# A change to a kernel

A Trainium2 kernel in raw Bass. Each change is traced through the code before it is run; then its result is given, and at the end why.

## The inputs

From the reference program:

~~~python
D_MODEL = 2048
BATCH = 1
SEQ = 256
DEPTH = 2
CHUNK = 64
N_MIXERS = 2
POOL_WINDOWS = (2, 4, 8, 16)
N_POOL_GROUPS = len(POOL_WINDOWS)
POOL_GROUP_DIM = D_MODEL // N_POOL_GROUPS
HGRN_EXPAND = 128
HGRN_HEADS = D_MODEL // HGRN_EXPAND
HGRN_DK = HGRN_EXPAND
HGRN_DV = D_MODEL // HGRN_HEADS
D_FF = -(-8 * D_MODEL // (3 * 256)) * 256
N_MOD = 6
EPS = 1e-6
kernel_name = 'hybrid_pool_hgrn2_adaln_trunk'
_drawn_inputs = setup_inputs
def setup_inputs(seed: int = 0) -> dict:
    key = jax.random.key(seed)
    ks = jax.random.split(key, 16)
    n_pool = (DEPTH + 1) // 2
    n_hgrn = DEPTH // 2
    D, G = D_MODEL, POOL_GROUP_DIM
    nrm = jax.random.normal
    f32 = jnp.float32
    return {
        'x': nrm(ks[0], (BATCH, SEQ, D), f32),
        'c': nrm(ks[1], (BATCH, D), f32),
        'norm_mix_gain': 1.0 + 0.02 * nrm(ks[2], (DEPTH, D), f32),
        'norm_ffn_gain': 1.0 + 0.02 * nrm(ks[3], (DEPTH, D), f32),
        'w_ada': 0.5 * D ** -0.5 * nrm(ks[4], (DEPTH, D, N_MOD * D), f32),
        'b_ada': 0.02 * nrm(ks[5], (DEPTH, N_MOD * D), f32),
        'pool_w': G ** -0.5 * nrm(ks[6], (n_pool, N_POOL_GROUPS, G, G), f32),
        'pool_scale': 1.0 + 0.02 * nrm(ks[7], (n_pool, D), f32),
        'hgrn_w_in': D ** -0.5 * nrm(ks[8], (n_hgrn, D, 4 * D), f32),
        'hgrn_w_out': D ** -0.5 * nrm(ks[9], (n_hgrn, D, D), f32),
        'hgrn_norm_gain': 1.0 + 0.02 * nrm(ks[10], (n_hgrn, D), f32),
        'hgrn_lb': 1.0 + 0.1 * nrm(ks[11], (DEPTH, D), f32),
        'w_ffn_in': D ** -0.5 * nrm(ks[12], (DEPTH, D, 2 * D_FF), f32),
        'w_ffn_out': D_FF ** -0.5 * nrm(ks[13], (DEPTH, D_FF, D), f32),
        'final_gain': 1.0 + 0.02 * nrm(ks[14], (D,), f32),
    }
def setup_inputs(seed=0):
    import zlib
    import numpy as np
    out = dict(_drawn_inputs(seed))
    spreads = {}
    factors = {'norm_mix_gain': 5.737,
     'norm_ffn_gain': 6.68,
     'pool_scale': 8.0,
     'hgrn_norm_gain': 8.0,
     'hgrn_lb': 3.54,
     'final_gain': 2.781}
    for name, (base, spread) in spreads.items():
        noise = np.random.default_rng([zlib.crc32(name.encode()), seed]).standard_normal(out[name].shape)
        drawn = base * np.exp(spread * noise) if base else spread * noise
        out[name] = __import__('jax').numpy.asarray(drawn.astype(out[name].dtype))
    for name, factor in factors.items():
        out[name] = (out[name] * factor).astype(out[name].dtype)
    return out
~~~

## The kernel

This version passes the check below. Parts that the changes do not touch are left out, as marked.

~~~python
from contextlib import ExitStack
import numpy as np
import concourse.bass as bass
from concourse import mybir
F32 = mybir.dt.float32
F32R = mybir.dt.float32r
BF16 = mybir.dt.bfloat16
ALU = mybir.AluOpType
ACT = mybir.ActivationFunctionType
AXX = mybir.AxisListType.X
P = 128
CH = 512
EPS = 1e-6
WINDOWS = (2, 4, 8, 16)
# ... lines 15 to 20 left out
    def get(self, name):
        return self.n.get(name, 0)
    def tick(self, name, k=1):
        self.n[name] = self.get(name) + k
def due(step, n, first, last):
    return [k for k in range(n) if first + k * (last - first + 1) // n == step]
def build(nc, x, c, norm_mix_gain, norm_ffn_gain, w_ada, b_ada, pool_w, pool_scale, hgrn_w_in,
          hgrn_w_out, hgrn_norm_gain, hgrn_lb, w_ffn_in, w_ffn_out, final_gain, out):
    D = x.shape[2]
    TB = x.shape[1] // P
    S = TB * P
    KD = D // P
    NCH = D // CH
    F = w_ffn_out.shape[1]
    KF = F // P
    NF = F // CH
    HG = CH // P
    HALF = KD // 2
    NL = 3 + len(LEVELS)
    UW = 2 * CH
# ... lines 41 to 48 stand in the diff
    TURN = 5
    HID = TURN + 8
    UPD = 16
    SUM = 3
    LA, LD = 7, 5
    TURN_F, TURN_Q, SELF = 24, 34, 37
    LEVEL = [[40 + 5 * j for j in range(NL - 2)]] * (NCH - 1) + [[40, 43, 46, 52, 55, 61, 64, 70]]
    TURN_OUT = [49, 58, 67]
    OUTPUT = [79] * (NCH - 1) + [74]
    SPAN_G = 4 * KD
    WUPDATE = [34, 39, 55]
    WFIRST = (NCH - 1) * HG
    C_A = NCH
    C_B = C_A + 2 * NA
# ... lines 63 to 71 left out
    A0, B0, H0, W0, IN1, OUT1 = (START[n] for n in (C_A, C_B, C_H, C_WOUT, C_IN1, C_OUT1))
    OUT0 = START[C_OUT0]
    FEATURES_B = A0 + 118
    SH_M, SC_M, G_M, SH_F, SC_F, G_F = range(6)
    HEAD = [(0, SH_M, 0), (0, SC_M, 0), (0, SH_M, 1), (0, SC_M, 1), (0, G_M, 0), (0, G_M, 1), (0, SH_F, 0), (0, SC_F, 0)]
    BEHIND = [((0, SH_F, 1), A0 + 2, A0 + 50, None), ((0, SC_F, 1), A0 + 56, A0 + 106, A0 + 116),
              ((0, G_F, 0), A0 + 118, A0 + 172, None), ((1, SH_M, 0), A0 + 180, A0 + 234, None),
              ((1, SH_M, 1), A0 + 242, A0 + 296, None), ((1, SC_M, 0), A0 + 304, OUT0 + 6, None),
              ((1, SC_M, 1), OUT0 + 14, OUT0 + 68, None), ((0, G_F, 1), OUT0 + 76, OUT0 + 132, OUT0 + 144),
              ((1, SH_F, 0), H0 + 20, H0 + 62, None), ((1, SH_F, 1), H0 + 68, H0 + 110, None),
              ((1, SC_F, 0), H0 + 116, H0 + 158, None), ((1, SC_F, 1), H0 + 164, H0 + 204, None),
              ((1, G_M, 0), H0 + 210, H0 + 246, None), ((1, G_M, 1), H0 + 254, W0 + 32, W0 + 47),
              ((1, G_F, 0), OUT1 - 116, OUT1 - 60, None), ((1, G_F, 1), OUT1 + 46, OUT1 + 84, OUT1 + 110)]
    UNITS = HEAD + [b[0] for b in BEHIND]
# ... lines 86 to 93 stand in the diff
    with ctx:
        def sb(name, shape, dt=F32, where=ctx):
            return where.enter_context(nc.sbuf_tensor(name, shape, dt))
        def sem(name):
            return ctx.enter_context(nc.semaphore(name))
        ones = sb("ones", [P, P])
        cols = sb("cols", [P, P])
        cond = sb("cond", [P, KD])
        mod = sb("mod", [P, 2, 2 * KD])
        gain = sb("gain", [P, KD])
        zero = sb("zero", [P, KD])
        lower = sb("lower", [P, KD])
        upper = sb("upper", [P, KD])
        ssq = sb("ssq", [P, TB, NCH])
# ... lines 108 to 114 stand in the diff
        h_hi = sb("h_hi", [P, KD, S], F32R)
        h_lo = sb("h_lo", [P, KD, S], F32R)
        raw = sb("raw", [P, RAW, 2, CH])
        w_hi = sb("w_hi", [P, SPL, 2, CH], F32R)
        w_lo = sb("w_lo", [P, SPL, 2, CH], F32R)
        ada = sb("ada", [P, ADA, UW])
        acc = sb("acc", [P, UW])
        feat = sb("feat", [P, 2, 2, S])
        gate = sb("gate", [P, 2, CH])
        tok = sb("tok", [P, TB, CH])
        with ExitStack() as pooling:
            pscale = sb("pscale", [P, NCH, CH], where=pooling)
            cond_rows = sb("cond_rows", [P, PE_FOLDS, P], where=pooling)
            padded = sb("padded", [P, HG, PAD + S], where=pooling)
            win = [sb(f"win{i}", [P, HG, PAD + S], where=pooling) for i in range(2)]
            diff = sb("diff", [P, HG, S], where=pooling)
            edge = sb("edge", [P, HG, PAD], where=pooling)
# ... lines 132 to 137 stand in the diff
        with ExitStack() as hgrn:
            fT = sb("fT", [P, HG, S], where=hgrn)
            kT = sb("kT", [P, HG, S], where=hgrn)
            bT = sb("bT", [P, HG, S], where=hgrn)
            qT = sb("qT", [P, HG, S], where=hgrn)
            dec = sb("dec", [P, 2, HG, S], where=hgrn)
            kdec = sb("kdec", [P, 2, HG, S], where=hgrn)
            qdec = sb("qdec", [P, 2, HG, P], where=hgrn)
            sdiag = sb("sdiag", [P, HG, TB, P], where=hgrn)
            scross = sb("scross", [P, HG, P], where=hgrn)
            smask = sb("smask", [P, HG * TB, P // 2], where=hgrn)
            vt = sb("vt", [P, TB, CH], where=hgrn)
            sg = sb("sg", [P, TB, CH], where=hgrn)
            og = sb("og", [P, TB, D], where=hgrn)
            keep = sb("keep", [P, HG * S], BF16, where=hgrn)
            masks = sb("masks", [P, len(LEVELS), P // 2], where=hgrn)
# ... lines 154 to 157 left out
        def bank_use(half, i, what, j=0):
            order = ["f", "q", "s"] + [("l", k) for k in range(NL - 2) if k % 2 == half]
            if i == NCH - 1:
                order = ["f", "q", "s"]
                steps = [(at, ("l", k)) for k, at in enumerate(LEVEL[i]) if k % 2 == half]
                steps += [(at, ("t", k)) for k, at in enumerate(TURN_OUT)]
                order += [x for _, x in sorted(steps)]
            order += ["o", ("t", NCH - 1)]
            return USES_BEFORE[half] + i * (4 + (NL - 2) // 2) + order.index((what, j) if what in "lt" else what) + 1
        USES_BEFORE = (1 + 3 * NCH + NF, 3 * NCH + NF)
        sq = fT[:, :, :].rearrange("p a s -> p (a s)").rearrange("p (t n) -> p t n", t=TB)
        feat_acc = feat[:, :, :, :].rearrange("p a b s -> p (a b s)")
        fgain = ada[:, 0:2].rearrange("p a n -> p (a n)")
        prod = [ctx.enter_context(nc.psum_tensor(f"prod{i}", [P, TB, CH], F32)) for i in range(2)]
        small = [ctx.enter_context(nc.psum_tensor(f"small{i}", [P, CH], F32)) for i in range(2)]
# ... lines 173 to 180 stand in the diff
        pscale_loaded = sem("pscale_loaded")
        rows_ready = sem("rows_ready")
        fgain_loaded = sem("fgain_loaded")
        stored = sem("stored")
        consts = sem("consts")
        hgrn_consts = sem("hgrn_consts")
        w_used = sem("w_used")
        unit_reduced = sem("unit_reduced")
        small_full = [sem(f"small_full{i}") for i in range(2)]
        hi_ready = sem("hi_ready")
        unit_taken = sem("unit_taken")
        cond_ready = sem("cond_ready")
        lb_exp = sem("lb_exp")
        squared = sem("squared")
        rstd_ready = sem("rstd_ready")
        table_ready = sem("table_ready")
# ... lines 197 to 203 left out
        unit_summed = sem("unit_summed")
# ... lines 205 to 218 left out
        fT_ready = sem("fT_ready")
        b_ready = sem("b_ready")
        arg_ready = sem("arg_ready")
        qk_ready = sem("qk_ready")
        s_masked = sem("s_masked")
        s_ready = sem("s_ready")
        ovar_step = sem("ovar_step")
        ovar_ready = sem("ovar_ready")
        og_ready = sem("og_ready")
        y_ready = sem("y_ready")
        prod_free = [sem(f"prod_free{i}") for i in range(2)]
        small_free = [sem(f"small_free{i}") for i in range(2)]
        def evacuated(eng, chunk):
# ... lines 232 to 237 stand in the diff
            return u - 1 if u < len(HEAD) else max(u, len(HEAD) - 1) if u > len(HEAD) else len(HEAD) - 1
        block = ctx.enter_context(nc.Block())
        @block.sync
        def _(sp):
            t = Tally()
            def load_w(src):
                n = t.get("raw")
                slot = n % RAW
                if n >= RAW:
                    sp.wait_ge(lo_ready, n - RAW + 1)
                sp.dma_start(raw[:, slot], src.rearrange("(a p) n -> p a n", p=P)).then_inc(raw_loaded[slot], 16)
                t.tick("raw")
            def load_ada():
                u, k = t.get("ada") // KD, t.get("ada") % KD
# ... lines 252 to 267 stand in the diff
                    load_ada()
            def load_chunk(src, at, first, n, loaded=0):
                for s in range(n):
                    if s % 2 == 0 and s >= loaded:
                        k = first + s
                        load_w(src[k * P:(k + 2) * P, at:at + CH])
                    for span in SPAN.values():
                        for _ in due(t.get("step"), KD, *span):
                            load_ada()
                    t.tick("step")
            at = 0
            for src in (c, norm_mix_gain, norm_ffn_gain, hgrn_norm_gain, hgrn_lb):
                n = src.shape[0] * KD
                sp.dma_start(rows[at:at + n, :], src.rearrange("l (k p) -> (l k) p", p=P)).then_inc(params_loaded, 16)
                at += n
            load_unit()
            for tb in range(TB):
                sp.dma_start(xs[:, tb], x[0, tb * P:(tb + 1) * P, :]).then_inc(x_loaded, 16)
# ... lines 286 to 293 left out
            sp.dma_start(pscale[:, :, :].rearrange("p a n -> p (a n)"),
# ... lines 295 to 314 left out
                load_chunk(hgrn_w_in[0], i * CH + 3 * D, 0, KD)
                if i + 1 < NCH:
                    load_chunk(hgrn_w_in[0], i * CH + (D + CH), 0, KD)
                    load_chunk(hgrn_w_in[0], i * CH + CH, 0, KD)
            for first, n in ((0, WFIRST), (WFIRST, HG)):
                for half in range(2):
                    load_chunk(hgrn_w_out[0], half * CH, first, n)
            for n in range(2, NCH):
                load_chunk(hgrn_w_out[0], n * CH, 0, KD)
            for j in range(NF):
                for o in range(2):
                    load_chunk(w_ffn_in[1], o * F + j * CH, 0, KD)
            for n in range(NCH):
# ... lines 328 to 334 stand in the diff
                sp.dma_start(out[0, tb * P:(tb + 1) * P, :], xs[:, tb]).then_inc(stored, 16)
            sp.wait_ge(stored, 16 * TB)
        N_CONSTS = 4 + PAD + 1
        N_HGRN_CONSTS = 4 + 2 * len(LEVELS)
        @block.gpsimd
        def _(pool):
            pool.memset(ident[:, :], 0.0).then_inc(consts, 1)
            pool.memset(ones[:, :], 1.0).then_inc(consts, 1)
            pool.memset(zero[:, :], 0.0).then_inc(consts, 1)
            pool.memset(padded[:, :, 0:PAD], 0.0).then_inc(consts, 1)
            for n in range(PAD):
                pool.memset(inv[:, n:n + 1], 1.0 / (n + 1)).then_inc(consts, 1)
            pool.wait_ge(consts, 4 + PAD)
# ... lines 348 to 365 left out
        def _(pe):
# ... lines 367 to 370 left out
            def filled(ins, n):
                ins.then_inc(small_full[n], 1)
                t.tick(f"small{n}")
            def segment(chunk, hi, lo, first, n, after=None, before=None, begin=True, end=True):
# ... lines 375 to 377 left out
                for s in range(n):
                    if before is not None:
                        before(s)
                    g, k = t.get("step"), first + s
                    slot = g // 2 % SPL
                    wh, wl = w_hi[:, slot, g % 2], w_lo[:, slot, g % 2]
                    if g % 2 == 0:
                        pe.wait_ge(lo_ready, g // 2 + 1)
                    for tb in range(TB):
# ... lines 387 to 390 left out
                        mm = pe.matmul(o, lo[:, k, ts], wh, start=False, stop=(end and s == n - 1))
                    if g % 2:
                        mm.then_inc(w_used, 1)
                    t.tick("step")
                    if after is not None:
                        after(s)
                    for u, (_, last) in SPAN.items():
                        if g == last + SUM:
                            reduce_unit(u)
            def product(hi, lo, first=0, after=None, before=None):
                chunk = t.get("chunk")
                segment(chunk, hi, lo, first, STEPS[chunk], after, before)
                t.tick("chunk")
            def h_product(after=None, before=None, first=0):
                product(h_hi, h_lo, first, after, before)
            def multiply_loads(u):
# ... lines 407 to 428 stand in the diff
                    bank(half)
                    for j in range(2):
                        for tb in range(TB):
                            o = (j * TB + tb) * P
                            mm = pe.transpose(small[half][:, o:o + P], block_of(tb, 2 * half + j), ident[:, :])
                    filled(mm, half)
            def turn_tok():
                turn(lambda tb, b: tok[:, tb, b * P:(b + 1) * P])
            def turn_normalised():
                t.tick("tok")
                pe.wait_ge(tok_ready, t.get("tok"))
                turn_tok()
            def turn_hidden(chunk_at):
                evacuated(pe, chunk_at)
                turn_tok()
            def features(k):
                if k == 0:
                    turn_normalised()
                if k % HG == 0 and k // HG + 1 < NCH:
                    turn_normalised()
                if k % 2 == 0:
                    t.tick("h")
                    pe.wait_ge(h_ready, t.get("h"))
# ... lines 452 to 464 stand in the diff
                t.tick("h", 2)
                pe.wait_ge(h_ready, t.get("h"))
                h_product(first=n * HG)
            multiply_loads(4)
            pool_product(0)
            pool_product(1)
            reduce_unit(4)
            multiply_loads(5)
            pool_product(2)
# ... lines 474 to 481 stand in the diff
                if s % 2 == 0:
                    t.tick("h")
                    pe.wait_ge(h_ready, t.get("h"))
            def second_features(_):
                if t.get("step") - 1 in (FEATURES_B + 2, FEATURES_B + 10):
                    turn_normalised()
            for c2 in range(2 * NA):
                h_product(second_features, None if c2 else first_half)
            def second_half(s):
                if s % 2 == 0:
                    t.tick("h")
                    pe.wait_ge(h_ready, t.get("h"))
            for j in range(NF):
# ... lines 495 to 516 left out
            def turn_heads(i, what, block_of, j=0):
                for half in range(2):
                    use = bank_use(half, i, what, j)
                    bank_of(half, use)
                    for b in range(2):
                        for tb in range(TB):
                            o = (b * TB + tb) * P
                            mm = pe.transpose(small[half][:, o:o + P], block_of(tb, 2 * half + b), ident[:, :])
                    mm.then_inc(small_full[half], 1)
            def self_scores(i, k):
# ... lines 527 to 530 left out
                for hd in (2 * k, 2 * k + 1):
                    for blk in range(TB):
                        o = ((hd % 2) * TB + blk) * P
                        ts = slice(blk * P, (blk + 1) * P)
                        mm = pe.matmul(small[k][:, o:o + P], kT[:, hd, ts], qT[:, hd, ts], start=True, stop=True)
                mm.then_inc(small_full[k], 1)
            def level_scores(i, j):
# ... lines 538 to 540 left out
                for hd in range(HG):
                    if j == 0:
                        mm = pe.matmul(small[b][:, hd * P:(hd + 1) * P], kdec[:, b, hd, 0:P], qdec[:, b, hd, :],
                                       start=True, stop=True)
                        continue
                    for blk in range(TB):
                        o = (hd * TB + blk) * H
                        mm = pe.matmul(small[b][:, o:o + H], kdec[:, b, hd, blk * P:(blk + 1) * P],
                                       qdec[:, b, hd, blk * H:(blk + 1) * H], start=True, stop=True)
                mm.then_inc(small_full[b], 1)
            def output(i):
                pe.wait_ge(s_ready, i + 1)
                evacuated(pe, C_H + 4 * i + 2)
                for tb in range(TB):
                    bank_of(tb, bank_use(tb, i, "o"))
                    for hd in range(HG):
# ... lines 557 to 559 left out
                        mm = pe.matmul(small[tb][:, hs], sdiag[:, hd, tb], vt[:, tb, hs], start=(tb == 0), stop=True)
                    mm.then_inc(small_full[tb], 1)
# ... lines 562 to 564 left out
            def recurrence(_):
# ... lines 566 to 585 left out
            for _ in range(4 * NCH - 1):
# ... lines 587 to 591 left out
            for first, n in ((0, WFIRST), (WFIRST, HG)):
                for half in range(2):
                    segment(C_WOUT + half, h_hi, h_lo, first, n, recurrence, None if half else output_features,
                            first == 0, first > 0)
# ... lines 596 to 608 left out
        def _(act):
            t = Tally()
            def hi():
                n = t.get("pair")
                r, slot = n % RAW, n % SPL
# ... lines 614 to 616 left out
                act.activation(w_hi[:, slot], raw[:, r], ACT.Copy).then_inc(hi_ready, 1)
                t.tick("pair")
            def ahead():
                for _ in range(AHEAD // 2):
                    hi()
            def chunk(before=None, done=0):
                for k in range(STEPS[t.get("chunk")]):
# ... lines 624 to 626 left out
                    if before is not None:
                        before(k)
# ... lines 629 to 632 left out
            def take_unit(u):
                layer, section, half = UNITS[u]
                act.wait_ge(unit_reduced, u + 1)
                if is_gate(u):
                    earlier = sum(is_gate(v) for v in range(u))
                    if earlier:
                        act.wait_ge(x_updated, 2 * earlier)
                    act.activation(gate[:, :, :], modp[:, :, :], ACT.Copy).then_inc(unit_taken, 1)
                    return
                at = (KD if section in (SC_M, SC_F) else 0) + half * UB
                act.activation(mod[:, 0 if section < SH_F else 1, at:at + UB], modp[:, 0, 0:UB], ACT.Copy).then_inc(unit_taken, 1)
# ... lines 644 to 654 left out
            def sqrt_table():
                if t.get("table"):
                    act.wait_ge(table_ready, t.get("table"))
                act.activation(spare[:, :], zero[:, 0:1], ACT.Sqrt).then_inc(table_ready, 1)
# ... lines 659 to 666 left out
            def modulate(gains, shifts, n, into=None):
                for half in range(2):
# ... lines 669 to 671 left out
                    for j in range(2):
                        k = n * HG + 2 * half + j
                        dst = feat[:, half, j] if into is None else into[:, 2 * half + j, PAD:]
                        ins = act.activation(dst, small[half][:, j * S:(j + 1) * S], ACT.Identity,
                                             bias=shifts[:, k:k + 1], scale=gains[:, k:k + 1])
                    ins.then_inc(small_free[half], 1)
# ... lines 678 to 689 left out
            act.activation(cond[:, :], cols[:, 0:KD], ACT.Silu).then_inc(cond_ready, 1)
# ... lines 691 to 693 left out
            act.wait_ge(cond_ready, 1)
            for k in range(PE_FOLDS):
                rows_k = act.activation(cond_rows[:, k], ones[:, :], ACT.Identity, bias=zero[:, 0:1], scale=cond[:, k:k + 1])
# ... lines 697 to 709 left out
            for _ in range(HG):
# ... lines 711 to 718 left out
            for _ in range(HG):
# ... lines 720 to 772 left out
            def ffn_out(layer):
# ... lines 774 to 780 left out
                if layer == 0:
# ... lines 782 to 798 left out
            def modulate_output(n):
                for half in range(2):
                    act.wait_ge(small_full[half], bank_use(half, NCH - 1, "t", n))
                    act.wait_ge(h_ready, t.get("h") - 1)
                    for j in range(2):
                        k = n * HG + 2 * half + j
                        ins = act.activation(feat[:, half, j], small[half][:, j * S:(j + 1) * S], ACT.Identity,
                                             bias=zero[:, k:k + 1], scale=cols[:, C_HGAIN + k:C_HGAIN + k + 1])
                    ins.then_inc(small_free[half], 1)
                    t.tick("h")
            def recurrence(_):
# ... lines 810 to 842 left out
            for _ in range(4 * NCH - 1):
# ... lines 844 to 870 left out
        def _(dve):
            t = Tally()
            def lo():
                n = t.get("pair")
                r, slot = n % RAW, n % SPL
                dve.wait_ge(hi_ready, n + 1)
                dve.tensor_tensor(w_lo[:, slot], raw[:, r], w_hi[:, slot], ALU.subtract).then_inc(lo_ready, 1)
                t.tick("pair")
            def ahead():
                for _ in range(AHEAD // 2):
                    lo()
            def chunk(after=None, done=0, before=None):
                for k in range(STEPS[t.get("chunk")]):
                    if before is not None:
                        before(k)
                    if k >= done and k % 2 == 0:
                        lo()
                    if after is not None:
                        after(k)
                    for span in SPAN.values():
                        for _ in due(t.get("step"), KD, *span):
                            fold()
# ... lines 893 to 921 stand in the diff
            def norm_root():
                dve.wait_ge(squared, t.get("sq"))
                dve.tensor_reduce(rstd[:, :], ssq[:, :, :], AXX, ALU.add).then_inc(var_step, 1)
                t.tick("var")
                dve.wait_ge(var_step, t.get("var"))
                dve.tensor_scalar(rstd[:, :], rstd[:, :], 1.0 / D, EPS, ALU.mult, ALU.add).then_inc(var_step, 1)
                t.tick("var")
                dve.wait_ge(var_step, t.get("var"))
                dve.reciprocal(rstd[:, :], rstd[:, :]).then_inc(var_ready, 1)
                t.tick("norm")
            def gains_of(gains, branch, first, n, unit):
                dve.wait_ge(unit_taken, unit + 1)
                dve.scalar_tensor_tensor(gain[:, first:first + n], mod[:, branch, KD + first:KD + first + n], 1.0,
                                         cols[:, gains + first:gains + first + n], ALU.add, ALU.mult).then_inc(gain_ready, 1)
            def norm_prepare(gains, branch, unit):
                gains_of(gains, branch, 0, KD, unit)
                norm_root()
            def normalise(n, turned=0):
# ... lines 940 to 945 left out
                for tb in range(TB):
                    ins = dve.tensor_scalar(tok[:, tb], xs[:, tb, n * CH:(n + 1) * CH], rstd[:, tb:tb + 1], None, ALU.mult)
                ins.then_inc(tok_ready, 1)
# ... lines 949 to 968 left out
            def update(chunk_at, at, gates, unit):
                par = chunk_at % 2
                multiplied(dve, chunk_at)
                dve.wait_ge(unit_taken, unit + 1)
# ... lines 973 to 976 left out
                dve.tensor_tensor(tok[:, :, :], prod[par][:, :, :], term, ALU.mult).then_inc(prod_free[par], 1)
                evacuated(dve, chunk_at)
                xc = xs[:, :, at * CH:(at + 1) * CH]
                dve.tensor_tensor(xc, xc, tok[:, :, :], ALU.add).then_inc(x_updated, 1)
# ... lines 981 to 993 left out
            dve.tensor_tensor(lbt[:, 0], lbt[:, 2], lbt[:, 3], ALU.add).then_inc(lb_ready, 1)
# ... lines 995 to 997 left out
            for l in range(2):
                dve.tensor_tensor(lbt[:, 2 + l], lbt[:, 2 + l], lbt[:, 1], ALU.mult).then_inc(lb_ready, 1)
            dve.wait_ge(lb_ready, 4)
            dve.tensor_tensor(lbt[:, 0], lbt[:, 2], lbt[:, 3], ALU.add).then_inc(lb_ready, 1)
# ... lines 1002 to 1004 left out
            dve.tensor_scalar(upper[:, :], lower[:, :], -1.0, 1.0, ALU.mult, ALU.add).then_inc(lb_ready, 1)
            dve.wait_ge(cond_ready, 1)
            t.tick("sq", NCH * TB)
            def pool_group(n, w, between):
                src, span, lo_end = padded, 1, 1
                def done(ins):
                    ins.then_inc(pool_step, 1)
                    t.tick("pool")
                    between()
                    dve.wait_ge(pool_step, t.get("pool"))
                t.tick("small0")
                t.tick("small1")
                dve.wait_ge(small_free[0], t.get("small0"))
                dve.wait_ge(small_free[1], t.get("small1"))
                while span < w:
                    dst = win[0] if src is not win[0] else win[1]
                    done(dve.tensor_tensor(dst[:, :, lo_end:], src[:, :, lo_end:],
                                           src[:, :, lo_end - span:PAD + S - span], ALU.add))
                    src, span = dst, 2 * span
                    lo_end += span
                h = padded[:, :, PAD:]
                done(dve.scalar_tensor_tensor(diff[:, :, :], src[:, :, PAD:], 1.0 / w, h, ALU.mult, ALU.subtract))
                done(dve.tensor_tensor(edge[:, :, 0:w], src[:, :, PAD:PAD + w],
                                       inv[:, 0:w].unsqueeze(1).to_broadcast([P, HG, w]), ALU.mult))
                done(dve.tensor_tensor(diff[:, :, 0:w], edge[:, :, 0:w], h[:, :, 0:w], ALU.subtract))
                split_h(diff[:, :, :], n * HG, HG).then_inc(h_ready, 2)
            def pool_update(n):
                dve.wait_ge(pscale_loaded, 16)
                dve.wait_ge(unit_taken, 5 + n // 2)
                dve.tensor_tensor(pscale[:, n], pscale[:, n], gate[:, n % 2], ALU.mult).then_inc(pscale_ready, 1)
                dve.wait_ge(pscale_ready, n + 1)
# ... lines 1036 to 1059 stand in the diff
                lo()
            pool_group(2, WINDOWS[2], nothing)
            pool_group(3, WINDOWS[3], fold)
            folds(KD - PE_FOLDS - 7)
            pool_update(0)
            pool_update(1)
# ... lines 1066 to 1085 stand in the diff
                if g == FEATURES_B:
                    gains_of(C_GFFN, 1, HALF, HALF, UNIT[(0, SC_F, 1)])
                    normalise(2)
                if g == FEATURES_B + 8:
                    normalise(3, 1)
                    split_feat(2)
                if g == FEATURES_B + 16:
                    split_feat(3)
            for c2 in range(2 * NA):
                def first_half(k):
                    if k == 0:
                        normalise(1, 1)
                        split_feat(0)
                        split_feat(1)
                chunk(in_a, 0 if c2 else AHEAD, None if c2 else first_half)
            def add_gate(j):
# ... lines 1102 to 1104 left out
                dve.tensor_tensor(tok[:, :, :], prod[0][:, :, :], part_gate[:, j], ALU.add).then_inc(prod_free[0], 1)
            def add_value(j):
                multiplied(dve, C_B + 2 * j + 1)
                pv = part_value[:, j]
                dve.tensor_tensor(pv, prod[1][:, :, :], pv, ALU.add).then_inc(prod_free[1], 1)
                dve.wait_ge(silu_ready, j + 1)
                evacuated(dve, C_B + 2 * j + 1)
                dve.tensor_tensor(tok[:, :, :], tok[:, :, :], pv, ALU.mult).then_inc(hidden_ready, 1)
            def take_value(base, j):
                multiplied(dve, base + 2 * j + 1)
                evacuated(dve, base + 2 * j)
                dve.tensor_tensor(tok[:, :, :], tok[:, :, :], prod[1][:, :, :], ALU.mult).then_inc(prod_free[1], 1)
# ... lines 1117 to 1137 left out
            def ffn_out(layer):
                base = C_OUT1 if layer else C_OUT0
                for n in range(NCH):
                    def in_out(k):
                        if n == 0 and k == LD - 1:
                            take_value(C_IN1 if layer else C_B, NF - 1)
                        if n == 0 and k in (HID, HID + 1):
                            low_hidden(NF - 1, k - HID)
                        if n and k == UPD:
                            update(base + n - 1, n - 1, gate[:, (n - 1) % 2], UNIT[(layer, G_F, (n - 1) // 2)])
                    chunk(in_out)
                if layer == 0:
                    ahead()
                update(base + NCH - 1, NCH - 1, gate[:, 1], UNIT[(layer, G_F, 1)])
# ... lines 1152 to 1154 left out
            def forget(i):
                for half in range(2):
                    dve.wait_ge(small_free[half], bank_use(half, i, "f"))
                for hd in range(HG):
                    ins = dve.tensor_scalar(fT[:, hd], fT[:, hd], upper[:, i * HG + hd:i * HG + hd + 1],
                                            lower[:, i * HG + hd:i * HG + hd + 1], ALU.mult, ALU.add)
                ins.then_inc(fT_ready, 1)
                dve.wait_ge(fT_ready, i + 1)
                dve.tensor_scalar(kT[:, :, :], fT[:, :, :], -1.0, 1.0, ALU.mult, ALU.add)
                dve.tensor_scalar(dec[:, 0], fT[:, :, :], LN_FLOOR, None, ALU.max).then_inc(f_ready, 1)
            def cumulate(i):
                dve.wait_ge(log_ready, i + 1)
                dve.tensor_tensor_scan(bT[:, :, :].rearrange("p a s -> p (a s)"), keep[:, :],
                                       dec[:, 1].rearrange("p a s -> p (a s)"), 0.0, ALU.mult, ALU.add).then_inc(b_ready, 1)
# ... lines 1169 to 1181 left out
            def decayed(i, j):
# ... lines 1183 to 1187 left out
                if j == 0:
                    dve.tensor_tensor(kd[:, :, 0:P], kT[:, :, 0:P], d[:, :, 0:P], ALU.mult)
                    dve.tensor_tensor(qd, qT[:, :, P:], d[:, :, P:], ALU.mult).then_inc(qk_ready, 1)
                    return
                h = LEVELS[j - 1]
                dve.tensor_tensor(b4(kd, h)[:, :, 0], b4(kT[:, :, :], h)[:, :, 0], b4(d, h)[:, :, 0], ALU.mult)
                dve.tensor_tensor(qd.rearrange("p a s -> p (a s)").rearrange("p (n h) -> p n h", h=h),
                                  b4(qT[:, :, :], h)[:, :, 1], b4(d, h)[:, :, 1], ALU.mult).then_inc(qk_ready, 1)
            def self_scores(i, k):
                dve.wait_ge(small_full[k], bank_use(k, i, "s"))
                dve.tensor_tensor(sdiag[:, 2 * k:2 * k + 2].rearrange("p a b s -> p (a b) s"),
                                  small[k][:, :].rearrange("p (n s) -> p n s", s=P),
                                  ident[:, :].unsqueeze(1).to_broadcast([P, 2 * TB, P]), ALU.mult).then_inc(small_free[k], 1)
            def level_scores(i, j):
# ... lines 1202 to 1211 left out
                dve.tensor_tensor(smask[:, :, :], small[bk][:, :].rearrange("p (n s) -> p n s", s=P // 2), m,
                                  ALU.mult).then_inc(small_free[bk], 1)
# ... lines 1214 to 1218 left out
                dve.tensor_tensor(target, target, smask[:, :, :].rearrange("p n s -> p (n s)").rearrange("p (n h) -> p n h", h=h),
                                  ALU.add).then_inc(s_ready if j == NL - 3 else s_masked, 1)
            def output_norm(i):
                dve.wait_ge(osq_ready, TB * (i + 1))
                dve.tensor_reduce(hn[:, :, :].rearrange("p a b -> p (a b)"),
                                  sq.rearrange("p a (b s) -> p (a b) s", s=P), AXX, ALU.add).then_inc(ovar_step, 1)
                dve.wait_ge(ovar_step, 2 * i + 1)
                dve.tensor_scalar(hn[:, :, :], hn[:, :, :], 1.0 / P, EPS, ALU.mult, ALU.add).then_inc(ovar_step, 1)
                dve.wait_ge(ovar_step, 2 * i + 2)
                dve.reciprocal(hn[:, :, :], hn[:, :, :]).then_inc(ovar_ready, 1)
            def output_gate(i):
                dve.wait_ge(orstd_ready, i + 1)
                for tb in range(TB):
                    o = og[:, tb, i * CH:(i + 1) * CH].rearrange("p (b s) -> p b s", s=P)
                    dve.tensor_tensor(o, small[tb][:, :].rearrange("p (b s) -> p b s", s=P),
                                      hn[:, tb].unsqueeze(2).to_broadcast([P, HG, P]), ALU.mult).then_inc(small_free[tb], 1)
# ... lines 1235 to 1238 left out
                dve.tensor_tensor(o, o, sg[:, :, :], ALU.mult).then_inc(og_ready, 1)
# ... lines 1240 to 1244 left out
            def recurrence(_):
# ... lines 1246 to 1273 left out
            for _ in range(4 * NCH - 1):
                chunk(recurrence)
            def in_wout(k):
                recurrence(k)
                for n, at in enumerate(WUPDATE):
                    if t.get("step") == W0 + at:
                        update(C_WOUT + n, n, gate[:, n % 2], UNIT[(1, G_M, n // 2)])
# ... lines 1281 to 1285 left out
            update(C_WOUT + NCH - 1, NCH - 1, gate[:, 1], UNIT[(1, G_M, 1)])
# ... lines 1287 to 1299 left out
            for tb in range(TB):
                dve.scalar_tensor_tensor(xs[:, tb], xs[:, tb], rstd[:, tb:tb + 1], fgain, ALU.mult, ALU.mult).then_inc(y_ready, 1)
_NAMES = ["x", "c", "norm_mix_gain", "norm_ffn_gain", "w_ada", "b_ada", "pool_w", "pool_scale", "hgrn_w_in",
# ... lines 1303 to 1316 left out
~~~

## The check

Each version is built for the chip and then run in the instruction-level simulator with its race detector on. The run must end, and the outputs must be finite and agree with the reference within bounds. A version can fail by a data race, a semaphore race, a deadlock, NaN or inf, wrong values, a read of memory that it has not written, or a refusal by the build. The simulator fills memory that was never written with NaN and refuses most reads of bytes that still belong to an earlier tile.

## Change 1, to the kernel above

~~~diff
--- before.py
+++ after.py
@@ -41,8 +41,8 @@
     UB = UW // P
     RAW = 4
     SPL = 4
-    ADA = 4
-    PE_FOLDS = 8
+    ADA, ADA_HEAD = 4, 16
+    PE_FOLDS, PE_COLUMNS = 8, 4
     AHEAD = 4
     NA = 9
     EVAC = 7
@@ -86,8 +86,13 @@
     SPAN = {len(HEAD) + n: b[1:3] for n, b in enumerate(BEHIND)}
     TAKE = {len(HEAD) + n: b[3] or b[2] + SUM + 8 for n, b in enumerate(BEHIND)}
     UNIT = {u: n for n, u in enumerate(UNITS)}
-    def first_fold(u):
-        return PE_FOLDS if UNITS[u] in ((0, G_M, 0), (0, G_M, 1)) else 0
+    def folded(u):
+        if u >= len(HEAD):
+            return 0, KD
+        return (PE_FOLDS, KD) if is_gate(u) else (0, KD - PE_COLUMNS)
+    def ada_slot(n):
+        head = len(HEAD) * KD
+        return (n % ADA_HEAD, n // ADA_HEAD) if n < head else (n % ADA, head // ADA_HEAD + (n - head) // ADA)
     def is_gate(u):
         return UNITS[u][1] in (G_M, G_F)
     ctx = ExitStack()
@@ -108,7 +113,7 @@
         rstd = sb("rstd", [P, TB])
         hn = sb("hn", [P, TB, HG])
         spare = sb("spare", [P, 1])
-        bias = sb("bias", [33, CH])
+        bias = sb("bias", [97, CH])
         FILL = 192
         sb("fill", [P, FILL], mybir.dt.uint8)
         xs = sb("xs", [P, TB, D])
@@ -132,6 +137,7 @@
             inv = sb("inv", [P, PAD], where=pooling)
             lbt = sb("lbt", [P, 4, KD], where=pooling)
             rows = sb("rows", [P, P], where=pooling)
+            ada_head = sb("ada_head", [P, ADA_HEAD - ADA, UW], where=pooling)
         with ExitStack() as partial:
             part_gate = sb("part_gate", [P, NF, TB, CH], where=partial)
             part_value = sb("part_value", [P, NA, TB, CH], where=partial)
@@ -173,8 +179,8 @@
         modp = ctx.enter_context(nc.psum_tensor("modp", [P, 2, CH], F32))
         C_GMIX, C_GFFN, C_HGAIN, C_LB = KD, 3 * KD, 5 * KD, 6 * KD
         raw_loaded = [sem(f"raw_loaded{i}") for i in range(RAW)]
-        ada_loaded = [sem(f"ada_loaded{i}") for i in range(ADA)]
-        ada_free = [sem(f"ada_free{i}") for i in range(ADA)]
+        ada_loaded = [sem(f"ada_loaded{i}") for i in range(ADA_HEAD)]
+        ada_free = [sem(f"ada_free{i}") for i in range(ADA_HEAD)]
         params_loaded = sem("params_loaded")
         x_loaded = sem("x_loaded")
         bias_loaded = sem("bias_loaded")
@@ -232,6 +238,14 @@
             eng.wait_ge(prod_free[chunk % 2], chunk // 2 + 1)
         def multiplied(eng, chunk):
             eng.wait_ge(w_used, pairs_through(chunk))
+        def ada_buffer(slot):
+            return ada[:, slot] if slot < ADA else ada_head[:, slot - ADA]
+        def ada_arrived(eng, n):
+            slot, before = ada_slot(n)
+            eng.wait_ge(ada_loaded[slot], 16 * (before + 1))
+        def ada_used(eng, n):
+            slot, before = ada_slot(n)
+            eng.wait_ge(ada_free[slot], before + 1)
         def unit_buffer(u):
             return feat_acc if u < len(HEAD) and u % 2 else acc[:, :]
         def buffer_uses(u):
@@ -252,16 +266,16 @@
                 layer, section, half = UNITS[u]
                 at = section * D + half * UW
                 if k == ADA:
-                    if u:
-                        sp.wait_ge(unit_summed, 2 * u)
+                    if u > 1:
+                        sp.wait_ge(unit_summed, 2 * (u - 1))
                     for r in range(2):
-                        sp.dma_start(bias[32 * r:32 * r + 1, :],
+                        row = 64 * (u % 2) + 32 * r
+                        sp.dma_start(bias[row:row + 1, :],
                                      b_ada[layer:layer + 1, at + r * CH:at + (r + 1) * CH]).then_inc(bias_loaded, 16)
-                n = t.get("ada")
-                slot = n % ADA
-                if n >= ADA:
-                    sp.wait_ge(ada_free[slot], n // ADA)
-                sp.dma_start(ada[:, slot], w_ada[layer, k * P:(k + 1) * P, at:at + UW]).then_inc(ada_loaded[slot], 16)
+                slot, before = ada_slot(t.get("ada"))
+                if before:
+                    sp.wait_ge(ada_free[slot], before)
+                sp.dma_start(ada_buffer(slot), w_ada[layer, k * P:(k + 1) * P, at:at + UW]).then_inc(ada_loaded[slot], 16)
                 t.tick("ada")
             def load_unit(first=0, last=KD):
                 for _ in range(first, last):
@@ -328,7 +342,7 @@
                 load_chunk(w_ffn_out[1], n * CH, 0, KF)
             assert t.get("ada") == KD * len(UNITS)
             for slot in range(2):
-                sp.wait_ge(ada_free[slot], t.get("ada") // ADA)
+                ada_used(sp, t.get("ada") - ADA + slot)
             sp.dma_start(fgain, final_gain.rearrange("(a n) -> a n", a=1).to_broadcast([P, D])).then_inc(fgain_loaded, 16)
             for tb in range(TB):
                 sp.wait_ge(y_ready, tb + 1)
@@ -407,22 +421,43 @@
                 pe.wait_ge(unit_taken, u)
                 for k in range(PE_FOLDS):
                     n = u * KD + k
-                    slot = n % ADA
-                    pe.wait_ge(ada_loaded[slot], 16 * (n // ADA + 1))
+                    slot, _ = ada_slot(n)
+                    ada_arrived(pe, n)
                     for o in range(2):
-                        mm = pe.matmul(modp[:, o], cond_rows[:, k], ada[:, slot, o * CH:(o + 1) * CH], start=(k == 0), stop=False)
+                        mm = pe.matmul(modp[:, o], cond_rows[:, k], ada_buffer(slot)[:, o * CH:(o + 1) * CH], start=(k == 0), stop=False)
                     mm.then_inc(ada_free[slot], 1)
+            def multiply_columns(u, last):
+                for k in range(KD - PE_COLUMNS, KD):
+                    n = u * KD + k
+                    slot, _ = ada_slot(n)
+                    ada_arrived(pe, n)
+                    for j in range(UB):
+                        mm = pe.matmul(modp[:, 0, j:j + 1], ada_buffer(slot)[:, j * P:(j + 1) * P], cond[:, k:k + 1], start=False,
+                                       stop=(last and k == KD - 1 and j == UB - 1))
+                    mm.then_inc(ada_free[slot], 1)
+            def sum_columns(u, first, last):
+                pe.wait_ge(unit_summed, 2 * (u + 1))
+                a = unit_buffer(u)
+                for j in range(UB):
+                    mm = pe.matmul(modp[:, 0, j:j + 1], a[:, j * P:(j + 1) * P], ones[:, 0:1], start=first, stop=(first or (last and j == UB - 1)))
+                mm.then_inc(unit_reduced, 1)
+            def head_unit(u):
+                if u:
+                    pe.wait_ge(unit_taken, u)
+                pe.matmul(modp[:, 0, 0:UB], ones[:, :], zero[:, 0:UB], start=True, stop=False)
+                multiply_columns(u, False)
+                sum_columns(u, False, True)
             def reduce_unit(u):
-                a, begun = unit_buffer(u), first_fold(u) > 0
+                if not is_gate(u):
+                    pe.wait_ge(unit_taken, u)
+                    sum_columns(u, True, True)
+                    return
+                a, begun = unit_buffer(u), u < len(HEAD)
                 pe.wait_ge(unit_summed, 2 * (u + 1))
-                if u and not begun:
+                if not begun:
                     pe.wait_ge(unit_taken, u)
-                if is_gate(u):
-                    for o in range(2):
-                        mm = pe.matmul(modp[:, o], ones[:, :], a[:, o * CH:(o + 1) * CH], start=not begun, stop=True)
-                else:
-                    for j in range(UB):
-                        mm = pe.matmul(modp[:, 0, j:j + 1], a[:, j * P:(j + 1) * P], ones[:, 0:1], start=True, stop=True)
+                for o in range(2):
+                    mm = pe.matmul(modp[:, o], ones[:, :], a[:, o * CH:(o + 1) * CH], start=not begun, stop=True)
                 mm.then_inc(unit_reduced, 1)
             def turn(block_of):
                 for half in range(2):
@@ -452,13 +487,14 @@
             pe.wait_ge(consts, N_CONSTS)
             pe.wait_ge(params_loaded, 16 * 5)
             filled(pe.transpose(small[0][:, 0:P], rows[:, :], ident[:, :]), 0)
-            reduce_unit(0)
+            pe.wait_ge(cond_ready, 1)
+            head_unit(0)
             turn_normalised()
-            reduce_unit(1)
+            head_unit(1)
             turn_normalised()
-            reduce_unit(2)
+            head_unit(2)
             turn_normalised()
-            reduce_unit(3)
+            head_unit(3)
             turn_normalised()
             pe.wait_ge(rows_ready, 1)
             def pool_product(n):
@@ -474,8 +510,8 @@
             pool_product(3)
             reduce_unit(5)
             turn_normalised()
-            reduce_unit(6)
-            reduce_unit(7)
+            head_unit(6)
+            head_unit(7)
             def first_half(s):
                 if s == 0:
                     turn_normalised()
@@ -893,29 +929,31 @@
                     t.tick("step")
                 t.tick("chunk")
             def fold():
-                n = t.get("ada")
-                u, k = n // KD, n % KD
-                first = first_fold(u)
-                if k < first:
-                    n, k = n + first - k, first
-                slot, a = n % ADA, unit_buffer(u)
+                u = t.get("unit")
+                first, last = folded(u)
+                k = first + t.get("folds")
+                n = u * KD + k
+                slot, _ = ada_slot(n)
+                a = unit_buffer(u)
+                if k == first and buffer_uses(u) > 0:
+                    dve.wait_ge(unit_reduced, buffer_uses(u))
+                ada_arrived(dve, n)
                 if k == first:
-                    if buffer_uses(u) > 0:
-                        dve.wait_ge(unit_reduced, buffer_uses(u))
-                dve.wait_ge(ada_loaded[slot], 16 * (n // ADA + 1))
-                if k == first:
-                    ins = dve.tensor_scalar(a, ada[:, slot], cond[:, k:k + 1], None, ALU.mult)
+                    ins = dve.tensor_scalar(a, ada_buffer(slot), cond[:, k:k + 1], None, ALU.mult)
                 else:
-                    dve.wait_ge(ada_free[(n - 1) % ADA], (n - 1) // ADA + 1)
-                    ins = dve.scalar_tensor_tensor(a, ada[:, slot], cond[:, k:k + 1], a, ALU.mult, ALU.add)
+                    ada_used(dve, n - 1)
+                    ins = dve.scalar_tensor_tensor(a, ada_buffer(slot), cond[:, k:k + 1], a, ALU.mult, ALU.add)
                 ins.then_inc(ada_free[slot], 1)
-                t.n["ada"] = n + 1
-                if k == KD - 1:
-                    dve.wait_ge(ada_free[slot], n // ADA + 1)
+                t.tick("folds")
+                if k == last - 1:
+                    ada_used(dve, n)
                     dve.wait_ge(bias_loaded, 32 * (u + 1))
                     for r in range(2):
-                        b = a[32 * r:32 * r + 1, r * CH:(r + 1) * CH]
-                        dve.tensor_tensor(b, b, bias[32 * r:32 * r + 1, :], ALU.add).then_inc(unit_summed, 1)
+                        row = 64 * (u % 2) + 32 * r
+                        b = a[row:row + 1, r * CH:(r + 1) * CH]
+                        dve.tensor_tensor(b, b, bias[row:row + 1, :], ALU.add).then_inc(unit_summed, 1)
+                    t.tick("unit")
+                    t.n["folds"] = 0
             def folds(n):
                 for _ in range(n):
                     fold()
@@ -1036,24 +1074,24 @@
                 update(n, n, pscale[:, n], 4 + n // 2)
             def nothing():
                 pass
-            folds(KD)
-            folds(8)
+            folds(KD - PE_COLUMNS)
+            folds(6)
             norm_root()
-            folds(4)
+            folds(3)
             normalise(0)
-            folds(4)
+            folds(3)
             dve.wait_ge(consts, N_CONSTS)
-            folds(4)
+            folds(3)
             gains_of(C_GMIX, 0, 0, HALF, 1)
             normalise(1, 1)
+            folds(1)
+            pool_group(0, WINDOWS[0], fold)
+            folds(4)
             folds(2)
-            pool_group(0, WINDOWS[0], fold)
-            folds(KD - 6 - 4)
-            folds(3)
             normalise(2, 1)
-            folds(2)
+            folds(1)
             pool_group(1, WINDOWS[1], fold)
-            folds(KD - 5 - 5)
+            folds(4)
             gains_of(C_GMIX, 0, HALF, HALF, 3)
             normalise(3, 1)
             for _ in range(HG):
@@ -1066,20 +1104,20 @@
             for _ in range(HG):
                 lo()
             folds(KD - PE_FOLDS)
-            folds(4)
+            folds(3)
             pool_update(2)
             folds(2)
             pool_update(3)
-            folds(4)
+            folds(2)
             norm_root()
             folds(2)
             normalise(0)
-            folds(4)
-            folds(12)
+            folds(3)
+            folds(9)
             t.tick("step", HG * NCH)
             t.tick("chunk", NCH)
             ahead()
-            folds(4)
+            folds(3)
             gains_of(C_GFFN, 1, 0, HALF, 7)
             def in_a(_):
                 g = t.get("step")
~~~

### Trace

1. The hunks in order.
   - Constants: `ADA, ADA_HEAD = 4, 16` and `PE_COLUMNS = 4`.
   - `folded`, `ada_slot`: the DVE's k range for each unit, and the slot and use count of each load.
   - `bias` grows from 33 to 97 partitions. `ada_head` [P, 12, 1024] joins the pooling scope.
   - `ada_loaded`, `ada_free` become 16 semaphores each. New helpers `ada_buffer`, `ada_arrived`, `ada_used`.
   - `load_ada`: bias rows alternate at 64*(u%2), and the `unit_summed` wait is one unit looser.
   - Final fgain wait uses `ada_used`.
   - PE: `multiply_columns`, `sum_columns`, `head_unit`, a rewritten `reduce_unit`; bank 0 of `modp`.
   - PE call order: a `cond_ready` wait, and `head_unit` for units 0-3, 6, 7.
   - DVE: `fold` with tallies `unit` and `folds`; new fold counts in the main line.

2. Slots. Do the counts join at the boundary? HEAD has 8 units of 16 loads, so n = 0..127 uses n%16, eight uses per slot. At n=128, slot 0, before = 8+0 = 8. At n=383, slot 3, before = 8+255//4 = 71. The load waits `ada_free[slot] >= before` and readers wait 16*(before+1). The count is continuous on slots 0-3; slots 4-15 stop at 8. The final `ada_used` covers n=380, 381, which are slots 0, 1 at 72, exactly the slots of `fgain`. Closed.

3. Space. `ada_head` is 12*4096 = 49152 bytes per partition. Pooling, taking PAD as 16: pscale 8192, cond_rows 4096, padded 4352, win 8704, diff 4096, edge 256, inv 64, lbt 256, rows 512, total 30528; with `ada_head` 79680. Partial: NF = 5632/512 = 11, so part_gate 45056 plus part_value 36864 = 81920. Pooling stays below partial, which already fits. The `bias` tile keeps its bytes per partition, as the allocator reserves them on all 128.

4. Can a part_gate or part_value write land on `ada_head` while a head load is still being read? Those tiles take the results of the in_a products, whose PE instructions follow `head_unit(7)`. That unit waits `unit_summed` 16, so the DVE's folds are over, and its own matmuls precede on a queue where, per the Trainium skill's TensorE page, matmuls complete in order. `multiplied` waits `w_used` from later matmuls. Every load was itself waited for. No overlap survives.

5. PSUM flags. `head_unit` first writes ones × zero into `modp[:, 0, 0:UB]` with start=True: this clears bank 0's bits and sets those of columns 0-7 to value 0. The column matmuls use start=False and add; `sum_columns(u, False, True)` adds the folded part. Contraction: lhsT `ada[:, j*P:(j+1)*P]`, rhs `cond[:, k:k+1]`, output [128,1], over k = 12..15; the DVE does k = 0..11. All 16 are counted once. Only column 7 gets stop=True, but `last_mm` has no effect on hardware. `unit_taken >= u` protects the previous unit's read. `zero` and `ones` come through `consts`, `cond` through the new `cond_ready` wait.

6. Fold counts. Unit 0: 12. Unit 1: 6+3+3 = 12. Unit 2: 3+1, then pool_group(0) with w=2 gives 1+3 = 4 folds, then 4: 12. Unit 3: 2+1, pool_group(1) gives 2+3 = 5, then 4: 12. Unit 4: k = 8..15, pool_group(3) gives 4+3 = 7 plus `folds(KD-PE_FOLDS-7)` = 1. Unit 5: 8. Unit 6: 3+2+2+2+3 = 12. Unit 7: 9+3 = 12. `gains_of` for units 1, 3, 7 comes only after those totals.

7. Deadlock? Unit 1's loads 12..15 wait for `head_unit(0)` columns, which need only unit 0's loads and `cond`. Unit 2's loads 12..15 wait for `head_unit(1)`, after normalise(0), which stands after unit 1's ninth fold and needs none of those loads. Unit 3's last four wait for `head_unit(2)`, after normalise(1), which stands after three folds of unit 2. The chain advances. The pool-weight order on SP is in lines left out; no printed line makes a cycle.

8. Bias rows. Rows 0/32 and 64/96 start in matching quadrants in both SBUF operands of the add; summing over partitions makes the row immaterial. Reuse of a row by unit u waits `unit_summed >= 2*(u-1)`, so unit u-2 has been added. The memory is safe from overwrite.

9. Bias semaphore. The single `bias_loaded` stays, with DVE waiting `bias_loaded >= 32*(u+1)`. Can unit 1's increments meet unit 0's wait? SP issues unit 0's two bias DMAs at k=4 of unit 0. At unit 1, k=4, `if u > 1` is false, so there is no `unit_summed` wait. The preceding loads n=16..19 wait only `ada_free[0..3] >= 1`, that is, folds k=0..3 of unit 0. The DVE's wait for 32 comes after fold k=11. So all four bias DMAs can be issued before that wait, with nothing that orders their increments on `bias_loaded`.

10. Does something else order unit 0's bias before unit 1's? SP never waits on `bias_loaded`; the DVE's only wait is the one in question. The Trainium skill's DMA page states that completion is not FIFO per issuing engine, and warns that two in-flight DMAs sharing one semaphore let a wait pass before the earlier one has landed. Removing the old wait `unit_summed >= 2*u` removed what kept one unit's pair in flight.

11. A middle trip: unit 3's bias waits `unit_summed >= 4` (units 0 and 1 added) and, by slot reuse, unit 2's fold k=3. Unit 2's add, waiting 96, has not been reached. Units 2 and 3 are both pending, so the same ambiguity recurs.

12. Weighing. Slots, fold counts, space, PSUM and buffer reuse close. The open fault is `bias_loaded`: from unit 0 the wait for 32 can be met by unit 1's increments, with nothing in the program ordering them. It depends on no value, only on the order relation, so a race detector should meet it at the first head units, as a semaphore race. The remaining doubt is whether the detector treats DMAs of one queue as ordered. The forecast is a semaphore race.

Verdict before the run: it fails with a semaphore race (chance of passing: 22 in 100).

### Result

The version failed with a semaphore race.

~~~text
SemaphoreRace: DVE (I-15761) waits for semaphore $138 bias_loaded >= 32, which can be met by SP (I-61) (incremented it to 16), SP (I-62) (incremented it to 32) and also by SP (I-85) (incremented it to 48), SP (I-86) (incremented it to 64): on hardware the wait may pass after either.
~~~

## Trying a fix

Step 9 found this: I-61 and I-62 are likely unit 0's bias pair and I-85 and I-86 unit 1's, both able to meet the DVE's 32. A repair must separate the two pairs in flight, so each row parity gets its own semaphore, keeping the looser load wait.

~~~diff
--- before.py
+++ after.py
@@ -184,5 +184,5 @@
         params_loaded = sem("params_loaded")
         x_loaded = sem("x_loaded")
-        bias_loaded = sem("bias_loaded")
+        bias_loaded = [sem(f"bias_loaded{i}") for i in range(2)]
         pscale_loaded = sem("pscale_loaded")
         rows_ready = sem("rows_ready")
@@ -272,5 +272,5 @@
                         row = 64 * (u % 2) + 32 * r
                         sp.dma_start(bias[row:row + 1, :],
-                                     b_ada[layer:layer + 1, at + r * CH:at + (r + 1) * CH]).then_inc(bias_loaded, 16)
+                                     b_ada[layer:layer + 1, at + r * CH:at + (r + 1) * CH]).then_inc(bias_loaded[u % 2], 16)
                 slot, before = ada_slot(t.get("ada"))
                 if before:
@@ -948,5 +948,5 @@
                 if k == last - 1:
                     ada_used(dve, n)
-                    dve.wait_ge(bias_loaded, 32 * (u + 1))
+                    dve.wait_ge(bias_loaded[u % 2], 32 * (u // 2 + 1))
                     for r in range(2):
                         row = 64 * (u % 2) + 32 * r
~~~

Unit u is the (u // 2 + 1)-th user of its parity, so 32 * (u // 2 + 1) counts exactly. Unit u + 2 issues its bias only after `unit_summed >= 2 * (u + 1)`, hence after unit u's wait, so no uncounted increment can meet it. One more semaphore is needed, likely within the 256 on the core, of which some are reserved. Left-out lines, the split `modp` sums and the shared `ada_free` counts could still hide a second fault, but their printed orders close. Chance of passing: 83 in 100.

The patched version passed the check.

The run confirms that one semaphore for each parity removes the race and builds; it was not run on a chip. The patch cures the fault: it adds no wait and gives up no overlap, so the looser guard `if u > 1:` and the alternating rows stay. It costs one semaphore more. The three edits belong together and were run only together. The message gives the totals 16 and 32, then 48 and 64; `load_ada` issues two bias DMAs for each unit, in unit order, so these are unit 0's pair and unit 1's pair.

## Why change 1 failed

The deciding rule is the Trainium skill's DMA page: when two DMAs in flight share one semaphore, a wait can pass before the earlier has landed. In the kernel before, SP's `unit_summed` wait for `2 * u` kept only one unit's pair in flight.

The page reports stale data seen on trn2 where two DMAs in flight shared one semaphore (this kernel was not run there).

The trace in hindsight. Steps 9 to 11 decided it: nothing orders the increments of one unit's bias pair before the next one's. The slot counts 71 and 72, the fold totals of 12 and 8, and 79680 against 81920 bytes recount the same.

Step 3 assumes PAD is 16, and step 7 leaves the pool-weight order on SP to left-out lines. The patched version keeps the same tiles and load order, and its pass shows that the tiles fit and that nothing deadlocks, but it does not show the value of PAD.

The result settles step 12's doubt: DMAs issued by SP are not taken as completing in order. No second fault showed.

To carry over. When a change double-buffers a DMA destination and loosens the wait that kept one transfer group in flight, check whether the completion semaphore is still shared by both groups. A wait that protects the buffer's bytes does not make a cumulative count identify which group landed.
